# A change to a kernel

A Trainium2 kernel in Tile. Each change is traced through the code before it is run; then its result is given, and at the end why.

## The inputs

From the reference program:

~~~python
D_MODEL = 1024
BATCH = 1
SEQ = 256
DEPTH = 1
DEC_BATCH = 1
DEC_SEQ = 2048
PAST_LEN = 128
GRID_W = 64
HEAD_DIM = 64
RWKV_WIDTH = D_MODEL // 2
RWKV_HEADS = RWKV_WIDTH // HEAD_DIM
ATT_WIDTH = D_MODEL - RWKV_WIDTH
ATT_Q_HEADS = ATT_WIDTH // HEAD_DIM
ATT_KV_HEADS = 2
ATT_GROUP = ATT_Q_HEADS // ATT_KV_HEADS
KV_WIDTH = ATT_KV_HEADS * HEAD_DIM
W_LORA = 64
A_LORA = 64
G_LORA = 128
D_FF = -(-8 * D_MODEL // (3 * 256)) * 256
Q_BLOCK = 128
ROPE_THETA = 10000.0
ROPE_PAIRS = HEAD_DIM // 4
NORM_EPS = 1e-6
LNX_EPS = 64e-5
RWKV_SPLIT = [RWKV_WIDTH, RWKV_WIDTH, RWKV_WIDTH, W_LORA, W_LORA, A_LORA, A_LORA, G_LORA]
RWKV_COLS = int(sum(RWKV_SPLIT))
ATT_SPLIT = [ATT_WIDTH, KV_WIDTH, KV_WIDTH]
IN_COLS = RWKV_COLS + int(sum(ATT_SPLIT))
RWKV_SPLIT_IDX = [int(i) for i in np.cumsum(RWKV_SPLIT)[:-1]]
ATT_SPLIT_IDX = [int(i) for i in np.cumsum(ATT_SPLIT)[:-1]]
kernel_name = 'hybrid_rwkv7_axial_gqa_encoder'
~~~

The reference program's inputs, by name, type and shape:

~~~text
x_prompt: float32 [1, 256, 1024]
x_sample: float32 [1, 2048, 1024]
norm1_g: float32 [1, 1024]
w_in: float32 [1, 1024, 2688]
mu_prev: float32 [1, 1920]
mu_next: float32 [1, 1920]
k_k: float32 [1, 512]
k_a: float32 [1, 512]
r_k: float32 [1, 8, 64]
w0_f: float32 [1, 512]
w_lora_f: float32 [1, 64, 512]
w0_b: float32 [1, 512]
w_lora_b: float32 [1, 64, 512]
a0_f: float32 [1, 512]
a_lora_f: float32 [1, 64, 512]
a0_b: float32 [1, 512]
a_lora_b: float32 [1, 64, 512]
g_lora: float32 [1, 128, 512]
lnx_w: float32 [1, 512]
lnx_b: float32 [1, 512]
q_gain: float32 [1, 64]
k_gain: float32 [1, 64]
w_out: float32 [1, 1024, 1024]
norm2_g: float32 [1, 1024]
ffn_gate: float32 [1, 1024, 2816]
ffn_up: float32 [1, 1024, 2816]
ffn_down: float32 [1, 2816, 1024]
norm_f_g: float32 [1024]
~~~

## The kernel

This version passes the check below. Parts that the changes do not touch are left out, as marked.

~~~python
from contextlib import ExitStack
import numpy as np
import concourse.bass as bass
from concourse import mybir
F32 = mybir.dt.float32
F32R = mybir.dt.float32r
BF16 = mybir.dt.bfloat16
AF = mybir.ActivationFunctionType
ALU = mybir.AluOpType
AX = mybir.AxisListType
PSUM = bass.MemoryType.PSUM
DRAM = bass.MemoryType.DRAM
P = 128
T = 2304
TP = 256
D = 1024
# ... lines 17 to 21 left out
NFF = FF // P
C = 64
NCH = T // C
CDEC = float(np.exp(-0.5))
KBLOCKS = [(0, 256)] + [(256 + 512 * i, 256 + 512 * (i + 1)) for i in range(4)]
# ... lines 27 to 29 left out
CT_ORDER = (12, 13, 14, 4, 0, 8, 15, 16, 17, 18, 19, 20, 5, 1, 9, 6, 2, 10, 7, 3, 11)
NGROUP = 5
E_STEPS = 5
N_EARLY = 2
# ... lines 34 to 42 stand in the diff
    return t + 1 if t < TP else t + 3
PV = {}
_o = 0
for _n, _w in (("mu_prev", 15), ("mu_next", 15), ("k_k", 4), ("k_a", 4), ("r_k", 4), ("w0_f", 4), ("w0_b", 4),
# ... lines 47 to 52 left out
for _n, _w in (("ident", 128), ("gmask_f", 128), ("gmask_b", 128), ("reset", 512), ("bd32", 128), ("bd64", 128),
# ... lines 54 to 57 left out
def const_arrays():
# ... lines 59 to 63 left out
    put("ident", np.eye(P))
# ... lines 65 to 68 left out
    put("reset", np.broadcast_to(np.arange(512) % C != 0, (P, 512)))
# ... lines 70 to 80 left out
class Kern:
    def __init__(self, tc, a, outs, dump=None):
        self.tc, self.nc, self.a, self.o = tc, tc.nc, a, outs
        self.dump = dump or {}
        self.dq = 0
    def ld(self, out, in_):
        self.nc.sync.dma_start(out=out, in_=in_)
# ... lines 88 to 91 left out
    def lda(self, out, in_):
        self.nc.scalar.dma_start(out=out, in_=in_)
    def consts0(self, pool):
        self.ident = pool.tile([P, P], F32, name="ident")
        self.ld(self.ident, self.a["cst"][:, 0:P])
        self.mhalf = pool.tile([P, 16], F32, name="mhalf")
        self.nc.vector.memset(self.mhalf, -0.5)
    def consts(self, pool):
        nc, a = self.nc, self.a
        cst = pool.tile([P, NCONST - P], F32, name="cst")
        self.ld(cst, a["cst"][:, P:])
        self.c = {n: cst[:, lo - P:hi - P] for n, (lo, hi) in CONST_COLS.items() if n != "ident"}
        pv = pool.tile([P, NPV], F32, name="pv")
        self.ld(pv, a["pvec"])
# ... lines 106 to 116 left out
        v.tensor_tensor(out=c0, in0=self.pv["mu_prev"], in1=self.pv["mu_next"], op=ALU.add)
        v.tensor_scalar(out=c0, in0=c0, scalar1=-1.0, scalar2=1.0, op0=ALU.mult, op1=ALU.add)
        v.tensor_scalar(out=new("nk_k", 4), in0=self.pv["k_k"], scalar1=-1.0, scalar2=None, op0=ALU.mult)
        v.tensor_scalar(out=new("hk_a", 4), in0=self.pv["k_a"], scalar1=0.5, scalar2=None, op0=ALU.mult)
        v.tensor_scalar(out=new("ik_a", 4), in0=self.pv["k_a"], scalar1=-0.5, scalar2=1.0, op0=ALU.mult, op1=ALU.add)
# ... lines 122 to 124 left out
    def bcast_row(self, pool, name, src, n):
        t = pool.tile([P, n], F32, name=name)
        self.ld(t, src.rearrange("(o n) -> o n", o=1).broadcast_to([P, n]))
        return t
    def rstd(self, pool, ss, n, scale, eps, tag):
        nc = self.nc
        r = pool.tile([P, n], F32, name=tag, tag=tag, bufs=4)
        nc.gpsimd.tensor_scalar(out=r, in0=ss, scalar1=scale, scalar2=eps, op0=ALU.mult, op1=ALU.add)
        nc.gpsimd.tensor_tensor(out=r, in0=r, in1=self.mhalf[:, :n], op=ALU.pow)
        return r
    def split(self, pool, src, shape, tag, bufs=2, hi_eng="act", lo_eng="dve"):
        nc = self.nc
        hi = pool.tile(shape, F32R, name=tag + "h", tag=tag + "h", bufs=bufs)
        lo = pool.tile(shape, F32R, name=tag + "l", tag=tag + "l", bufs=bufs)
        self.split_into(hi, lo, src, hi_eng, lo_eng)
        return hi, lo
# ... lines 141 to 154 left out
    def row_rstd(self, sb, x_t, junk="junk"):
        junk = sb.tile([P, D], BF16, name="junk", tag=junk, bufs=1)
        ss = sb.tile([P, 1], F32, name="ss", tag="ss", bufs=2)
        self.nc.scalar.activation(out=junk, in_=x_t, func=AF.Square, accum_out=ss)
        return self.rstd(sb, ss, 1, 1.0 / D, 1e-6, "rstd")
    def norm_T(self, sb, ps, x_t, g_bc, hi, lo, j, h=None):
        nc = self.nc
        r = self.row_rstd(sb, x_t)
        h = x_t if h is None else h
        nc.vector.scalar_tensor_tensor(out=h, in0=x_t, scalar=r, in1=g_bc, op0=ALU.mult, op1=ALU.mult)
        for q in range(2):
            tp = ps.tile([P, 4, P], F32, name="tp", tag="tp", bufs=2)
            for i in range(4):
                nc.tensor.transpose(tp[:, i, :], h[:, (q * 4 + i) * P:(q * 4 + i + 1) * P], self.ident)
            self.split_into(hi[:, q * 4:q * 4 + 4, j * P:(j + 1) * P], lo[:, q * 4:q * 4 + 4, j * P:(j + 1) * P], tp)
    def mm3(self, out, ahi, alo, bhi, blo, first, last):
        mm = self.nc.tensor.matmul
        mm(out, ahi, bhi, start=first, stop=False)
        mm(out, ahi, blo, start=False, stop=False)
        mm(out, alo, bhi, start=False, stop=last)
    def load_split(self, sb, src, shape, tag, bufs, raw_bufs, lo_eng="dve"):
# ... lines 176 to 181 left out
    def norm_chunks(self, c0, n, sb, ps):
        chunks = []
        for c in range(c0, c0 + n):
            hi = sb.tile([P, KD, 384], F32R, name="hThi", tag="hThi", bufs=3)
            lo = sb.tile([P, KD, 384], F32R, name="hTlo", tag="hTlo", bufs=3)
            chunks.append((hi, lo))
            for j in range(3):
                t0 = c * 384 + j * P
                if c0:
                    x_t = sb.tile([P, D], F32, name="x_t", tag="x_t", bufs=XB)
                    self.ld(x_t, self.x_rows(t0, P))
# ... lines 193 to 196 left out
    def in_proj(self, c0, chunks, sb, ps):
        nc, a = self.nc, self.a
        rope = None
        for ct in CT_ORDER:
            whi, wlo = self.load_split(sb, a["w_in"][ct].rearrange("p (k n) -> p k n", n=P), [P, KD, P], "wi", 2, 1)
            for c, (hi, lo) in enumerate(chunks, c0):
# ... lines 203 to 226 left out
        for _ in rope:
            yield None
    def qk_rope(self, t0, sb, ps):
# ... lines 230 to 238 left out
        for q, w in ((0, 4), (4, 2)):
            tp = ps.tile([P, 4, P], F32, name="tp", tag="tp", bufs=2)
# ... lines 241 to 276 left out
        w = [e["sb"].tile([P, P], F32, name=n, tag=n, bufs=2) for n in ("wl", "al", "gl")]
# ... lines 278 to 283 left out
    def shift(self, sb, ct, t0, n, tag, bufs=2):
# ... lines 285 to 295 left out
        nc, sb, t0, n = self.nc, e["sb"], e["t0"], e["n"]
# ... lines 297 to 302 left out
    def e_head(self, e, p):
        nc, sb, ps, t0, n = self.nc, e["sb"], e["ps"], e["t0"], e["n"]
# ... lines 305 to 314 left out
        pst = ps.tile([P, 512], F32, name="pa", tag="pa", bufs=1)
        for j in range(nt):
            nc.tensor.matmul(pst[:, 2 * j:2 * j + 2], sq[:, j * P:(j + 1) * P], self.c["hsel"], start=True, stop=True)
        ss = sb.tile([P, 8], F32, name="kss", tag="kss", bufs=2)[:, :2 * nt]
        dve.tensor_scalar(out=ss, in0=pst[:, :2 * nt], scalar1=1e-12, scalar2=None, op0=ALU.max)
# ... lines 320 to 329 left out
        for j in range(nt):
            nc.tensor.matmul(psr[:, j * P:(j + 1) * P], rb[:, j * P:(j + 1) * P], self.ident, start=True, stop=True)
# ... lines 332 to 336 left out
        for j in range(nt):
            nc.tensor.transpose(psv[:, j * P:(j + 1) * P], vs[:, j * P:(j + 1) * P], self.ident)
# ... lines 339 to 342 left out
        e[p] = dict(ks=ks, rs=rs, vs=vs, kkn=kkn, kd=[None, None], thw=e["thw"], ads=e["ads"], sgd=e["sgd"], w=self.e_weights(e, p))
        yield
    def e_dir(self, e, p, d):
        nc, sb, ps, t0, n, bi = self.nc, e["sb"], e["ps"], e["t0"], e["n"], e["bi"]
        act, dve, pool = nc.scalar.activation, nc.vector, nc.gpsimd
        nch, ch0 = n // C, t0 // C
# ... lines 349 to 355 left out
        cv = lambda t: t.rearrange("p (c t) -> p c t", t=C)
        def T(tag, bufs=2, shape=(P, 512)):
            return sb.tile(list(shape), F32, name=tag, tag=tag, bufs=bufs)
# ... lines 359 to 361 left out
        act(out=lw, in_=psu[:, :n], func=AF.Tanh, scale=0.5, bias=self.dv["hw0_" + dn][:, pc])
        yield
        pool.tensor_scalar(out=lw, in0=lw, scalar1=0.5 * CDEC, scalar2=0.5 * CDEC, op0=ALU.mult, op1=ALU.add)
# ... lines 365 to 367 left out
        act(out=ta, in_=psa[:, :n], func=AF.Tanh, scale=0.5, bias=self.dv["ha0_" + dn][:, pc])
        yield
        lv = lw if d == 0 else lw[:, ::-1]
        dve.tensor_tensor_scan(lv, self.c["reset"][:, :n], lv, 0.0, op0=ALU.mult, op1=ALU.add)
        kd = T("kd", 3)[:, :n]
        pool.tensor_scalar(out=kd, in0=ta, scalar1=self.dv["hk_a"][:, pc], scalar2=self.dv["ik_a"][:, pc],
                           op0=ALU.mult, op1=ALU.add)
# ... lines 375 to 377 left out
        act(out=e1[:, :nch, 1 - d:65 - d], in_=cv(lw), func=AF.Exp, scale=-1.0)
        w_in, w_ex = e1[:, :nch, 1 - d:65 - d], e1[:, :nch, d:64 + d]
        b = ta
        pool.tensor_scalar(out=b, in0=ta, scalar1=-0.5, scalar2=-0.5, op0=ALU.mult, op1=ALU.add)
        yield
        act(out=lw, in_=lw, func=AF.Exp)
        pool.tensor_tensor(out=kd, in0=kd, in1=ks, op=ALU.mult)
        q["kd"][d] = kd
# ... lines 386 to 394 left out
        for c in range(nch):
            for h in range(2):
                rows = slice(h * 64, h * 64 + 64)
                nc.tensor.matmul(psU[rows, c * C:(c + 1) * C], bk[rows, c, 0:64], ar[rows, c, 0:64], start=True, stop=True)
        dve.tensor_tensor(out=ar[:, :, 64:128], in0=cv(rs), in1=w_in, op=ALU.mult)
        yield
        dve.tensor_tensor(out=bk[:, :, 64:128], in0=cv(kd), in1=cv(lw), op=ALU.mult)
        lo, hi = (0, TP // C) if t0 < TP else (TP // C, NCH)
        at = ch0 if d == 0 else lo + hi - ch0 - nch
        pool.tensor_scalar(out=self.wc[:, d, p, at:at + nch], in0=e1[:, :nch, 64 - 64 * d][:, ::1 - 2 * d], scalar1=1.0,
                           scalar2=0.0, op0=ALU.mult, op1=ALU.add)
# ... lines 406 to 414 left out
    def e_tail(self, e, p):
        nc, sb, ps, t0, n = self.nc, e["sb"], e["ps"], e["t0"], e["n"]
# ... lines 417 to 421 left out
        kds = q["kd"]
        pool.tensor_tensor(out=kds[0], in0=kds[0], in1=kds[1], op=ALU.add)
        psg = ps.tile([P, 512], F32, name="pc", tag="pc", bufs=1)
        nc.tensor.matmul(psg[:, :n], q["w"][2], q["sgd"], start=True, stop=True)
        gs = sb.tile([P, 512], F32, name="gs", tag="gs", bufs=1)[:, :n]
        act(out=gs, in_=psg[:, :n], func=AF.Copy)
# ... lines 428 to 439 left out
        dve.scalar_tensor_tensor(out=bg, in0=bg, scalar=self.pv["lnx_b"][:, pc], in1=gs, op0=ALU.add, op1=ALU.mult)
        self.st(self.bgd[p][:, ts], bg)
        yield
    def e_phase(self, sb, ps):
        units = []
        for i, blocks in enumerate(RW_READY):
            es = [dict(bi=b, t0=BLOCKS[b][0], n=BLOCKS[b][1] - BLOCKS[b][0], sb=sb, ps=ps) for b in blocks]
            units += [(e, p, i) for p in range(4) for e in es]
        def head(e, p, i):
            while self.projected < (i, p):
                yield
            yield from self.e_head(e, p)
        for _ in head(*units[0]):
            yield
        for i in range(len(units) + 1):
            gens = []
            if i > 0:
                gens.append(self.e_tail(*units[i - 1][:2]))
            if i < len(units):
                gens += [self.e_dir(*units[i][:2], 0), self.e_dir(*units[i][:2], 1)]
            if i + 1 < len(units):
                gens.append(head(*units[i + 1]))
            while gens:
                for g in list(gens):
                    if next(g, g) is g:
                        gens.remove(g)
                yield
    def inv_block(self, bi, d, sb, eng):
# ... lines 468 to 473 left out
        def T(tag, shape, bufs=1):
            return sb.tile(shape, F32, name=tag, tag=tag, bufs=bufs)
# ... lines 476 to 478 left out
        for b in range(2):
            self.ld(n_t[b * nu:(b + 1) * nu], u[:, bl(b), bl(b)])
        tr = "p i j -> p j i"
        n_v = n_t.rearrange(tr) if d == 0 else n_t
        xs = I()[:np_]
        tm = I()[:np_]
        xf = xs.rearrange("p i j -> p (i j)")
# ... lines 486 to 492 stand in the diff
                              in1=xs[:, j:j + 1, :j + 1].broadcast_to(sh), op=ALU.mult)
# ... lines 494 to 500 stand in the diff
            self.st(x[:, bl(b), bl(b)], nat[b * nu:(b + 1) * nu])
        f = "p i j -> p (i j)"
        self.st(self.xpt[d][bi].rearrange("u i j -> u (i j)"), trn[pb * nu:(pb + 1) * nu].rearrange(f))
        self.st(self.xq[d][bi].rearrange("u i j -> u (i j)"), nat[qb * nu:(qb + 1) * nu].rearrange(f))
# ... lines 505 to 507 left out
        self.ld(xq, self.xq[d][bi].rearrange("(g u) q t -> (u q) g t", u=4))
        ops = []
        for u0 in range(0, nu, 32):
            w = min(32, nu - u0)
            upq, xpt = I()[:32, :w], I()[:32, :w]
# ... lines 513 to 519 stand in the diff
            upq, xpt = ops[g0 // 8]
            ps1 = self.inv_psum()
            for g in range(4):
                us = slice((g0 % 8 + g) * 4, (g0 % 8 + g) * 4 + 4)
# ... lines 524 to 535 left out
    def inverses(self, sb):
        self.ready = []
        for bi, d in ((0, 0), (4, 1), (1, 0), (3, 1), (2, 0), (2, 1), (3, 0), (1, 1), (4, 0), (0, 1)):
            eng = self.nc.gpsimd if (bi, d) in INV_POOL else self.nc.vector
            yield from self.inv_block(bi, d, sb, eng)
            self.ready.append((bi, d))
            yield
    def blk(self, c):
        bi = max(i for i in range(len(BLOCKS)) if BLOCKS[i][0] // C <= c)
        return bi, c - BLOCKS[bi][0] // C
    def scan_load(self, step, sb):
        def T(tag, shape, bufs):
            return sb.tile(shape, F32, name=tag, tag=tag, bufs=bufs)
        sav = T("sav", [P, 2, 4, 2, C], 2)
        o = self.sq[step["c"]] = dict(sav=sav, cl=[], bk=[], x=[], bkt=[], v=[])
        for d, c in enumerate(step["c"]):
# ... lines 552 to 555 left out
            for e in range(2):
                rows = slice(e * 64, e * 64 + 64)
                self.ld(cl[rows, e], self.ard[d][bi][:, rows, cs].rearrange("q p t -> p q t"))
            bk = T("bk_", [P, 4, P], 2)
            self.ld(bk, self.bkd[d][bi][:, :, cs].rearrange("q p t -> p q t"))
            x = T("x_", [P, 4, C], 4)
            for e in range(2):
                self.ld(x[e * 64:e * 64 + 64], self.xd[d][gr][:, e, off + j].rearrange("q s t -> s q t"))
            v = self.vtd[bi][j * C:(j + 1) * C, :]
            self.ld(sav[64:128, d].rearrange("p q e c -> p (q e c)"), v)
            for n, t in (("bk", bk), ("cl", cl), ("x", x), ("v", v.rearrange("t (q e c) -> t q e c", e=2, c=C))):
                o[n].append(t)
        o["mrb"] = T("mrb", [C, 2, 4, 2, C], 2)
    def scan_gram(self, step, d, sb, ps):
        nc, dve = self.nc, self.nc.vector
        o = self.sq[step["c"]]
        bk, cl, mrb = o["bk"][d], o["cl"][d], o["mrb"]
        gm = self.c["gmask_" + "fb"[d]]
        psgs = [ps.tile([P, 4, P], F32, name="g", tag="g", bufs=2) for _ in range(2)]
# ... lines 575 to 578 left out
        for e in range(2):
# ... lines 580 to 583 left out
            mr = sb.tile([C, 4, C], F32, name="mr", tag="mr", bufs=2)
            nc.scalar.copy(out=mr, in_=psg[0:64, :, 64:128])
            nc.gpsimd.tensor_tensor(out=mrb[:, d, :, e, :], in0=mr, op=ALU.mult,
                                    in1=gm[0:64, 64:128].rearrange("p (o t) -> p o t", o=1).broadcast_to([64, 4, C]))
    def scan_turn(self, step, sb, ps):
        o = self.sq[step["c"]]
        for bk in o["bk"]:
            psg = ps.tile([P, 4, P], F32, name="g", tag="g", bufs=2)
            for q in range(4):
                self.nc.tensor.transpose(psg[:, q, :], bk[:, q, :], self.ident)
            bkt = sb.tile([P, 4, P], F32, name="bkt", tag="bkt", bufs=3)
            self.nc.scalar.copy(out=bkt, in_=psg)
            o["bkt"].append(bkt)
    def scan_sv(self, step, st, sb):
        sv = sb.tile([P, 2, 4, 2, C], F32, name="sv", tag="sv", bufs=2)
        for d, v in enumerate(self.sq[step["c"]]["v"]):
            self.ld(sv[64:128, d, :, 0, :], v[:, :, 0, :])
            self.ld(sv[0:64, d, :, 1, :], v[:, :, 1, :])
        if st[0] is None:
            st[0] = sb.tile([P, 2, 4, C], F32, name="sc", tag="sc", bufs=2)
# ... lines 604 to 607 left out
        self.nc.gpsimd.tensor_scalar(out=g[64:128, :, 1, :], in0=st[0][64:128].rearrange(f), scalar1=1.0, scalar2=0.0,
                                     op0=ALU.mult, op1=ALU.add)
        st[1] = sv
    def scan_chain(self, step, nxt, sb, ps):
        nc = self.nc
        act, dve = nc.scalar, nc.vector
        st, first = step["st"], step["first"]
        o = self.sq[step["c"]]
        cl, x, sav, mrb, bkt = (o[k] for k in ("cl", "x", "sav", "mrb", "bkt"))
        f = "p d q c -> p (d q) c"
        def T(tag, shape, bufs):
            return sb.tile(shape, F32, name=tag, tag=tag, bufs=bufs)
        if st[1] is None:
            self.scan_sv(step, st, sb)
# ... lines 622 to 626 left out
        ry = T("ry", [P, 2, 4, C], 1)
        act.copy(out=ry, in_=hb)
        yield
        for d, q, e, rows in heads:
            nc.tensor.matmul(hb[rows, d, q, :], x[d][rows, q, :], ry[rows, d, q, :], start=True, stop=True)
# ... lines 632 to 637 stand in the diff
        t = T("st", [P, 2, 4, C], 1)
        dve.tensor_tensor(out=t, in0=hb, in1=st[0], op=ALU.add)
        sc = T("sc", [P, 2, 4, C], 2)
        dve.tensor_tensor(out=sc.rearrange(f), in0=t.rearrange(f), op=ALU.mult, in1=self.wc[:, :, :, step["at"]:step["at"] + 1]
                          .rearrange("p d q o -> p (d q) o").broadcast_to([P, 8, C]))
        st[0] = sc
        psy = ps.tile([P, 2, 4, C], F32, name="g", tag="g", bufs=2)
        for d, q, e, rows in heads:
            nc.tensor.matmul(psy[rows, d, q, :], cl[d][:, e, q, 64:128], sv[:, d, q, e, :], start=d + q == 0, stop=False,
                             skip_group_check=True)
# ... lines 648 to 653 stand in the diff
            y1 = T("y1", [P, 2, 4, C], 1)
            act.copy(out=y1, in_=psy)
            for d, c in enumerate(step["c"]):
# ... lines 657 to 673 stand in the diff
        dve, pool = nc.vector, nc.gpsimd
        t0 = tile * P
        def T(tag, shape, bufs=1):
            return sb.tile(shape, F32, name=tag, tag=tag, bufs=bufs)
        hv = y.rearrange("p k q c -> p (k q) c")
        bc = lambda t: t.rearrange("p (h o) -> p h o", o=1).broadcast_to([P, 8, C])
# ... lines 680 to 705 stand in the diff
        f = "p j e t -> p (j e t)"
        pool.tensor_tensor(out=yo.rearrange(f), in0=yo.rearrange(f), in1=bg.rearrange(f), op=ALU.add)
        for q in range(4):
            self.st(dr(self.yT[q][tile // 6], t0 % 768), half(yo, q))
    def scan(self, back, sb, ps):
        self.yt, self.ydone = {}, {}
        self.hb = ps.tile([P, 2, 4, C], F32, name="hb")
        self.sq = {}
        steps = []
        for lo, hi in ((4, NCH), (0, 4)):
            n = hi - lo
            st = [None, None]
            steps += [dict(c=(lo + i, hi - 1 - i), at=lo + i, st=st, first=2 * i < n) for i in range(n)]
        def load(k):
            if k < len(steps):
                for d, c in enumerate(steps[k]["c"]):
# ... lines 722 to 732 stand in the diff
            self.scan_gram(steps[0], d, sb, ps)
            yield 0.5
        self.scan_turn(steps[0], sb, ps)
        load(1)
        yield 0.5
        for k, step in enumerate(steps):
            last = k + 1 == len(steps)
            chain = self.scan_chain(step, None if last or steps[k + 1]["st"] is not step["st"] else steps[k + 1], sb, ps)
            for d in range(2):
# ... lines 742 to 761 stand in the diff
        kv, raws = {}, {}
        def load(b):
            if b < len(KBLOCKS):
                t0, t1 = KBLOCKS[b]
                w = (t1 - t0) // P
# ... lines 767 to 774 stand in the diff
        for b, (t0, t1) in enumerate(KBLOCKS):
            w = (t1 - t0) // P
            kh = sb.tile([P, w * P], F32R, name=f"kh{b}", tag=f"kh{b}", bufs=1)
            kl = sb.tile([P, w * P], F32R, name=f"kl{b}", tag=f"kl{b}", bufs=1)
            vs = sb.tile([P, w, 2, 64], F32R, name=f"vst{b}", tag=f"vst{b}", bufs=1)
            kd, vr = raws.pop(b)
            tp = ps.tile([P, 4, P], F32, name="as", tag="as", bufs=2)
            for j in range(w):
                nc.tensor.transpose(tp[:, j, :], kd[:, j].rearrange("p a c -> p (a c)"), self.ident)
            self.split_into(kh, kl, tp[:, :w].rearrange("p j t -> p (j t)"))
            self.split_into(vs[:, :, 0, :], vs[:, :, 1, :], vr)
            kv[b] = (kh, kl, vs)
            load(b + 1)
            yield kv
    def att_q(self, g, t0, sb, ps):
# ... lines 790 to 796 stand in the diff
            nc.tensor.transpose(tp[:, h, :], qd[:, h].rearrange("p a c -> p (a c)"), self.ident)
        qs = sb.tile([P, 4, P], F32R, name="qs", tag="qs", bufs=2)
        nc.scalar.copy(out=qs, in_=tp)
        nc.vector.tensor_tensor(out=qs[64:128], in0=tp[64:128], in1=qs[64:128].bitcast(F32), op=ALU.subtract)
        self.att_qs = qs
        yield
    def att_scores(self, qs, t0, kv, sb, ps):
        nc = self.nc
        act, dve, pool = nc.scalar, nc.vector, nc.gpsimd
        parts = [0] if t0 < TP else [1, 2, 3, 4]
        nh = len(parts)
        hw = KBLOCKS[parts[0]][1] - KBLOCKS[parts[0]][0]
        def S(tag, shape, bufs=2):
            return sb.tile(shape, F32, name=tag, tag=tag, bufs=bufs)
        nm = S("nm", [P, 4, 4])[:, :, :nh]
        ls = S("ls", [P, 4, 4])[:, :, :nh]
        pt = {}
        for i in range(nh):
            kh, kl = kv[parts[i]][:2]
            for h in range(4):
# ... lines 817 to 835 stand in the diff
        dve.tensor_tensor(out=f, in0=f, in1=bc(mx), op=ALU.mult)
        for i in range(nh):
# ... lines 838 to 844 stand in the diff
        pt, parts, nk = p
        pso = ps.tile([P, 512], F32, name="ao", tag="ao", bufs=1)
        keys = [(i, k) for i in range(len(parts)) for k in range(nk)]
        def turned(i, k):
# ... lines 849 to 856 stand in the diff
                hl.append(turned(*keys[n + 1]))
            yield
            lhs = kv[parts[i]][2][:, k].rearrange("p a c -> p (a c)")
            for m, t in enumerate(hl[n]):
# ... lines 861 to 863 left out
        o = sb.tile([C, 4, P], F32, name="ov", tag="ov", bufs=2)
        of = o.rearrange("p h q -> p (h q)")
        act.copy(out=of, in_=pso[64:128])
        dve.tensor_tensor(out=of, in0=pso[0:64], in1=of, op=ALU.add)
        for h in range(4):
            hh = g * 4 + h
            store.dma_start(out=self.yT[4 + hh // 2][t0 // 768][(hh % 2) * 64:(hh % 2) * 64 + 64, t0 % 768:t0 % 768 + P],
                            in_=o[:, h, :])
# ... lines 872 to 878 stand in the diff
        for g in heads:
            qg = self.att_q(g, tiles[0] * P, sb, ps)
# ... lines 881 to 886 stand in the diff
                yield
            for _ in kvs:
                yield
            next(qg)
            for n, j in enumerate(tiles):
                qs, qg = self.att_qs, iter(())
# ... lines 893 to 908 stand in the diff
            yield
    def out_ffn(self, b, fsb, sb, ps):
        nc, a = self.nc, self.a
        act, dve, pool = nc.scalar, nc.vector, nc.gpsimd
# ... lines 913 to 923 left out
        def W(src):
            raw = RAW()
            self.ld(raw, src)
            return [t.rearrange("p (k n) -> p k n", n=512) for t in SP(raw)]
        def gain(src):
            t = sb.tile([P, D], F32, name="gain", tag="gain", bufs=1)
            self.ld(t, src.rearrange("(o n) -> o n", o=1).broadcast_to([P, D]))
# ... lines 931 to 933 left out
        for k in range(KD):
            raw = RAW()[:, :768]
            self.ld(raw, self.yT[k][b])
            t = HT([P, 2, 768])
            self.split_into(t[:, 0, :], t[:, 1, :], raw)
            y.append(t)
            if k % 2:
                wo.append(W(a["w_out"][k // 2, 0]))
        xw = []
        for j in range(6):
            t = sb.tile([P, D], F32, name="xw", tag="xw", bufs=6)
            self.ld(t, self.x_rows(b * 768 + j * P, P))
            xw.append(t)
# ... lines 947 to 950 left out
        acc = [ACC() for _ in range(6)]
# ... lines 952 to 954 left out
        for j in range(6):
            dve.tensor_tensor(out=xw[j][:, 0:512], in0=acc[j], in1=xw[j][:, 0:512], op=ALU.add)
# ... lines 957 to 963 left out
        units = [(w, f) for f in range(0, NFF, 2) for w in ("ffn_gate", "ffn_up")]
        raws = {}
        def load(u):
            if u < len(units):
                w, f = units[u]
                raws[u] = RAW(), RAW()
                for i in range(2):
                    self.ld(raws[u][i], a[w][f + i])
        def weights(u):
            r0, r1 = raws.pop(u)
            a11, a12, a21, a22 = r0[:, 0:512], r0[:, 512:], r1[:, 0:512], r1[:, 512:]
            s = sb.tile([P, 4, 512], F32, name="sw", tag="sw", bufs=1)
            pool.tensor_tensor(out=s[:, 0, :], in0=a21, in1=a22, op=ALU.add)
            k4 = lambda t: t.rearrange("p (k n) -> p k n", n=P)
            out = []
            def add(hl):
                for i in range(0, hl[0].shape[-1], 512):
                    out.append([k4(t[:, i:i + 512]) for t in hl])
            add(SP(r0))
# ... lines 983 to 986 left out
            add(SP(s[:, 0:2, :].rearrange("p a n -> p (a n)")))
# ... lines 988 to 990 left out
            add(SP(s[:, 2:4, :].rearrange("p a n -> p (a n)")))
            yield out
            add(SP(a22, "w2", 512, 2))
# ... lines 994 to 996 left out
        def turn(j):
            t, jj = j // 3, j % 3
            for q in range(2):
                tp = ACC().rearrange("p (i t) -> p i t", t=P)
                for i in range(4):
                    nc.tensor.transpose(tp[:, i, :], hs[j][:, (q * 4 + i) * P:(q * 4 + i + 1) * P], self.ident)
                act.copy(out=B[q][t][:, :, jj * P:jj * P + P], in_=tp)
        for j in range(6):
# ... lines 1005 to 1007 left out
            dve.tensor_tensor(out=xw[j][:, 512:1024], in0=acc[j], in1=xw[j][:, 512:1024], op=ALU.add)
            pool.dma_start(out=self.xs[b][j], in_=xw[j])
# ... lines 1010 to 1016 left out
            hs.append(h)
# ... lines 1018 to 1021 left out
            if j == 4:
                wts = [weights(0), weights(1)]
                wt = [next(wts[0])]
                op("b11", B[0][0])
                op("b21", B[1][0])
        def product(acc, x, y_, first):
            for k in range(4):
                for i, (l, r) in enumerate(((0, 0), (0, 1), (1, 0))):
                    nc.tensor.matmul(acc, x[l][:, k, :], y_[r][:, k, :], start=first and k == 0 and i == 0,
                                     stop=k == 3 and i == 2, skip_group_check=True)
        class Unit:
            def __init__(self, u, wt):
                self.up, self.wt = units[u][0] == "ffn_up", wt
                self.A, self.B, self.D, self.E = (None,) * 4
                self.c = sb.tile([P, 4, 384], F32, name="cg", tag="cg", bufs=4)
            def done(self, i, x, fi, ti):
                c = self.c[:, i, :]
                dve.tensor_tensor(out=c, in0=x, in1=c, op=ALU.add)
                if not self.up:
                    th = sb.tile([P, 384], F32, name="th", tag="th", bufs=2)
                    act.activation(out=th, in_=c, func=AF.Tanh, scale=0.5)
                    dve.scalar_tensor_tensor(out=c, in0=th, scalar=1.0, in1=c, op0=ALU.add, op1=ALU.mult)
# ... lines 1044 to 1046 left out
            def steps(self):
                if self.up:
                    self.hp = [sb.tile([P, 768], F32, name="hid", tag="xw", bufs=6) for _ in range(2)]
# ... lines 1050 to 1059 left out
                product(Dk, wt[2], ops["t1"], True)
# ... lines 1061 to 1078 left out
        next(p0)
# ... lines 1080 to 1106 left out
        for _ in p0:
            next(wts[1], None)
        load(2)
        ring = {}
        for u, (w, f) in enumerate(units):
# ... lines 1112 to 1114 left out
            nw = weights(u + 1) if u + 1 < len(units) else iter(())
            if u == 1:
                unit, pr = u1, p1
                for _ in wts[1]:
# ... lines 1119 to 1124 left out
            for _ in pr:
                wn = next(nw, wn)
# ... lines 1127 to 1137 left out
        for n in range(2):
            acc = [ACC() for _ in range(6)]
            order_f = [keep, keep + 2] + list(range(0, keep, 2)) if n == 0 else list(range(0, NFF, 2))
            for fi, f in enumerate(order_f):
# ... lines 1142 to 1144 left out
                else:
                    if f not in hp:
                        hp[f] = HT([P, 2, 768], F32)
                        self.ld(hp[f], self.hd[b][f:f + 2].rearrange("f p t -> p f t"))
                    src = [hp[f][:, i, :] for i in range(2)]
                hs = []
                for i in range(2):
                    t = HT([P, 2, 768])
                    self.split_into(t[:, 0, :], t[:, 1, :], src[i])
                    hs.append(t)
# ... lines 1155 to 1163 left out
                if n == 0 and fi == 3:
                    for j in range(6):
                        xw[j] = sb.tile([P, D], F32, name="xw", tag="xw", bufs=6)
                        self.ld(xw[j], self.xs[b][j])
            ns = slice(n * 512, n * 512 + 512)
            for j in range(6):
                dve.tensor_tensor(out=xw[j][:, ns], in0=acc[j], in1=xw[j][:, ns], op=ALU.add)
# ... lines 1171 to 1178 left out
    def setup_dram(self, dr):
        self.yd = [dr.tile([P, 4, C], F32, name=f"yd{c}") for c in range(NCH)]
        self.yT = [[dr.tile([P, 768], F32, name=f"yT{k}{b}") for b in range(3)] for k in range(KD)]
        ng = [sum((b - a) // C for a, b, g, _ in BLOCKS if g == i) for i in range(NGROUP)]
        nu = [8 * n for n in ng]
        self.xd = [[dr.tile([4, 2, nu[i] // 8, C, C], F32, name=f"xd{d}{i}") for i in range(NGROUP)] for d in range(2)]
# ... lines 1185 to 1187 left out
        nch = [(b - a) // C for a, b, _, _ in BLOCKS]
        self.ard = [[dr.tile([4, P, nch[i] * P], F32, name=f"ard{d}{i}") for i in nb] for d in range(2)]
        self.bkd = [[dr.tile([4, P, nch[i] * P], F32, name=f"bkd{d}{i}") for i in nb] for d in range(2)]
        self.ud = [[dr.tile([4, 2, ng[i], C, C], F32, name=f"ud{d}{i}") for i in range(NGROUP)] for d in range(2)]
# ... lines 1192 to 1195 left out
        self.qd = dr.tile([T, 512], F32, name="qd")
        self.kd = dr.tile([T, 128], F32, name="kd")
        self.xs = [dr.tile([6, P, D], F32, name=f"xs{b}") for b in range(3)]
        self.hd = [dr.tile([NFF, P, 768], F32, name=f"hd{b}") for b in range(3)]
        self.vd = dr.tile([T, 128], F32, name="vd")
# ... lines 1201 to 1212 left out
    def build(self):
        tc, nc = self.tc, self.nc
        with ExitStack() as es:
            dr = es.enter_context(tc.tile_pool(name="dr", bufs=1, space=DRAM))
# ... lines 1217 to 1223 left out
            def run(g):
                for _ in g:
                    pass
            st_c, st_e, st_p1, st_at, st_iv, st_ff = (ExitStack() for _ in range(6))
            cp = st_c.enter_context(tc.tile_pool(name="cp", bufs=1, reuse_waits="tile", side="right"))
            c, sb, ps = pools(st_p1, "in", "left")
            first = [sum(P1_CHUNKS[:i]) for i in range(len(P1_CHUNKS))]
            norms = [self.norm_chunks(c0, n, sb, ps) for c0, n in zip(first, P1_CHUNKS)]
            chunks = [None] * len(first)
            with tc.tile_pool(name="x0", bufs=1, reuse_waits="tile", side="right") as xp:
                self.x0 = [xp.tile([P, D], F32, name=f"x0{j}") for j in range(3 * P1_CHUNKS[0])]
                self.ld(self.x0[0], self.x_rows(0, P))
                self.phase1_consts(c)
                self.consts0(cp0)
                for j in range(1, 3 * P1_CHUNKS[0]):
                    self.ld(self.x0[j], self.x_rows(j * P, P))
                for ch in norms[0]:
# ... lines 1241 to 1247 left out
            for i, c0 in enumerate(first):
                for n, ct in enumerate(self.in_proj(c0, chunks[i], sb, ps)):
                    if ct in (8, 9, 10, 11):
                        self.projected = (i, ct - 8)
                    for _ in range(E_STEPS):
                        next(eg, None)
                    if i + 1 < len(first):
                        chunks[i + 1] = next(norms[i + 1], chunks[i + 1])
            st_p1.close()
            _, asb, aps = pools(st_at, "at", "left")
            back = self.inverses(st_iv.enter_context(tc.tile_pool(name="iv", bufs=1, reuse_waits="tile", side="left")))
            self.inv_psum = lambda: eps.tile([P, 4, P], F32, name="pc", tag="pc", bufs=1)
            next(back)
            att = self.attention(asb, aps)
            def beside(g, rate):
                due = 0.0
                for r in g:
                    if g is eg and len(self.ready) < N_EARLY:
                        next(back)
                    due += rate * (r or 1)
                    while due >= 1:
                        next(att, None)
                        due -= 1
            beside(eg, RATE_E)
            def early():
                while any(b not in self.ready for b in ((0, 0), (4, 1))):
                    next(back)
                    yield 1
            beside(early(), 0.5)
            st_e.close()
# ... lines 1278 to 1288 stand in the diff
            fr = st_ff.enter_context(tc.tile_pool(name="fr", bufs=1, reuse_waits="tile", side="right"))
            c, sb, ps = pools(st_ff, "ff", "left")
            for b in FF_ORDER:
                self.out_ffn(b, fr, sb, ps)
# ... lines 1293 to 1316 left out
def kernel(**inputs):
    import concourse.bacc as _bacc
    import concourse.tile as _tile
    from concourse.bass_utils import run_bass_kernel_spmd as _run
# ... lines 1321 to 1330 left out
~~~

## The check

Each version is built for the chip and then run in the instruction-level simulator with its race detector on. The run must end, and the outputs must be finite and agree with the reference within bounds. A version can fail by a data race, a semaphore race, a deadlock, NaN or inf, wrong values, a read of memory that it has not written, or a refusal by the build. The simulator fills memory that was never written with NaN and refuses most reads of bytes that still belong to an earlier tile. Tile gives a tile its slot at its first write; tiles of one tag take their slots in the order in which the code first writes them, while other ready work may be reordered; a deadlock over slots is found when the kernel is built.

## Change 1, to the kernel above

~~~diff
--- before.py
+++ after.py
@@ -34,9 +34,9 @@
 INV_POOL = ((3, 1), (2, 1), (1, 1), (0, 1))
 FF_ORDER = (1, 0, 2)
 ATT_ORDER = (6, 7, 8, 9, 10, 11, 0, 1, 2, 3, 4, 5, 12, 13, 14, 15, 16, 17)
-AHEAD = 300
-ATT_LAG = 2
+ATT_LAG = 3
 RATE_E, RATE_S = 1.0, 3.45
+FIXED = {mybir.EngineType.PE, mybir.EngineType.DVE, mybir.EngineType.Activation}
 PB, XB, W_BUFS = 22, 2, 4
 ZW = T + 4
 def zcol(t):
@@ -486,7 +486,8 @@
         nc.gpsimd.memset(xf, 0.0)
         nc.gpsimd.memset(xf[:, 0:1024:33], 1.0)
         self.st(x[:, bl(1 - d), bl(d)], self.a["zeros"][:nu].rearrange("p (i j) -> p i j", j=32))
-        yield
+        for _ in range(5):
+            yield
         for j in range(31):
             sh = [np_, 31 - j, j + 1]
             eng.tensor_tensor(out=tm[:, j + 1:, :j + 1], in0=n_v[:, j + 1:, j:j + 1].broadcast_to(sh),
@@ -494,7 +495,7 @@
             eng.tensor_tensor(out=xs[:, j + 1:, :j + 1], in0=xs[:, j + 1:, :j + 1], in1=tm[:, j + 1:, :j + 1], op=ALU.add)
             yield
         xt = n_t
-        nc.vector.tensor_copy(out=xt, in_=xs.rearrange(tr))
+        eng.tensor_copy(out=xt, in_=xs.rearrange(tr))
         nat, trn = (xt, xs) if d == 0 else (xs, xt)
         pb, qb = (0, 1) if d == 0 else (1, 0)
         for b in range(2):
@@ -513,7 +514,7 @@
             self.ld(upq, u[u0:u0 + w, bl(pb), bl(qb)].rearrange("u m q -> m u q"))
             self.ld(xpt, self.xpt[d][bi][u0:u0 + w].rearrange("u m s -> m u s"))
             ops.append((upq, xpt))
-        for _ in range(16):
+        for _ in range(16 if eng is nc.vector else 24):
             yield
         xo = T("xo", [P, 16, 32])
         for g0 in range(0, ng, 4):
@@ -632,6 +633,11 @@
         sg = sav.rearrange("p d q e c -> p (d q) e c")
         act.copy(out=sg[0:64, :, 0, :], in_=hb[0:64].rearrange(f))
         act.copy(out=sg[0:64, :, 1, :], in_=hb[64:128].rearrange(f))
+        y2 = []
+        if not first:
+            for c in step["c"]:
+                y2.append(T("y2", [P, 4, C], 2))
+                self.ld(y2[-1], self.yd[c])
         yield
         for d, q, e, rows in heads:
             nc.tensor.matmul(hb[rows, d, q, :], bkt[d][:, q, rows], sav[:, d, q, e, :], start=True, stop=True)
@@ -648,6 +654,7 @@
         for d, q, e, rows in heads:
             nc.tensor.matmul(psy[rows, d, q, :], mrb[:, d, q, e, :], sav[0:64, d, q, e, :], start=False, stop=d + q == 4,
                              skip_group_check=True)
+        yield
         if nxt is not None:
             self.scan_sv(nxt, st, sb)
         if first:
@@ -657,17 +664,14 @@
                 self.st(self.yd[c], y1[:, d])
         else:
             for d, c in enumerate(step["c"]):
-                y2 = T("y2", [P, 4, C], 2)
-                self.ld(y2, self.yd[c])
                 tile = c // 2
                 if tile not in self.yt:
                     self.yt[tile] = T("yt", [P, 2, 4, C], 2)
                 yt = self.yt[tile]
-                dve.tensor_tensor(out=yt[:, c % 2], in0=psy[:, d], in1=y2, op=ALU.add)
+                dve.tensor_tensor(out=yt[:, c % 2], in0=psy[:, d], in1=y2[d], op=ALU.add)
                 self.ydone[tile] = self.ydone.get(tile, 0) + 1
                 if self.ydone[tile] == 2:
                     self.outs.append(self.scan_out(tile, yt, sb, ps))
-                    next(self.outs[-1])
         yield
     def scan_out(self, tile, y, sb, ps):
         nc = self.nc
@@ -680,26 +684,29 @@
         s1 = T("s1", [P, 8], 2)
         dve.tensor_reduce(out=s1, in_=hv, axis=AX.X, op=ALU.add)
         pool.tensor_scalar(out=s1, in0=s1, scalar1=1.0 / C, scalar2=0.0, op0=ALU.mult, op1=ALU.add)
+        yield
         dve.tensor_tensor(out=hv, in0=hv, in1=bc(s1), op=ALU.subtract)
         sq = T("ysq", [P, 8, C])
         nc.scalar.activation(out=sq, in_=hv, func=AF.Square)
+        yield
         s2 = T("s2", [P, 8], 2)
         dve.tensor_reduce(out=s2, in_=sq, axis=AX.X, op=ALU.add)
         r = self.rstd(sb, s2, 8, 1.0 / C, 64e-5, "r8")
+        yield
         dve.tensor_tensor(out=hv, in0=hv, in1=bc(r), op=ALU.mult)
-        yield
-        pst = ps.tile([P, 2, 2, P], F32, name="g", tag="g", bufs=2)
-        for k in range(2):
-            for j in range(2):
-                nc.tensor.transpose(pst[:, j, k, :], y[:, k, 2 * j:2 * j + 2, :].rearrange("p q c -> p (q c)"), self.ident)
         g = T("yg", [P, 2, 2, P], 1)
         bg = T("ybg", [P, 2, 2, P], 1)
-        yo = T("yo", [P, 2, 2, P], 1)
         half = lambda t, q: t[q % 2 * 64:q % 2 * 64 + 64, q // 2]
         dr = lambda t, t0=t0: t.rearrange("(e c) t -> c e t", e=2)[:, :, t0:t0 + P]
         for q in range(4):
             self.ld(half(g, q), dr(self.gdr[q]))
             self.ld(half(bg, q), dr(self.bgd[q]))
+        yield
+        pst = ps.tile([P, 2, 2, P], F32, name="g", tag="g", bufs=2)
+        for k in range(2):
+            for j in range(2):
+                nc.tensor.transpose(pst[:, j, k, :], y[:, k, 2 * j:2 * j + 2, :].rearrange("p q c -> p (q c)"), self.ident)
+        yo = T("yo", [P, 2, 2, P], 1)
         for j in range(2):
             v = lambda t: t[:, j].rearrange("p e (k t) -> p e k t", k=2)
             dve.tensor_tensor(out=v(yo), in0=pst[:, j].rearrange("p k (e t) -> p e k t", e=2), in1=v(g), op=ALU.mult)
@@ -722,11 +729,16 @@
                     while (BLOCKS[self.blk(c)[0]][2], d) not in self.ready:
                         next(back, None)
                 self.scan_load(steps[k], sb)
+        def norms():
+            while self.outs and next(self.outs[0], self) is self:
+                self.outs.pop(0)
         def rest(k):
             n = 8 if k < 4 else 5
             for i in range(n):
                 next(back, None)
                 yield 1 / n
+                if i % 2 == 1:
+                    norms()
         self.outs = []
         load(0)
         for d in range(2):
@@ -742,20 +754,19 @@
                 next(chain)
                 if not last:
                     self.scan_gram(steps[k + 1], d, sb, ps)
-                for i, r in enumerate(rest(k)):
-                    if d == 0 and i == 2:
-                        for g in self.outs:
-                            next(g, None)
-                        self.outs = []
-                    yield r
+                yield from rest(k)
             next(chain)
-            yield from rest(k)
+            for i, r in enumerate(rest(k)):
+                if i == 2:
+                    next(chain)
+                yield r
             if not last:
                 self.scan_turn(steps[k + 1], sb, ps)
             load(k + 2)
             yield from rest(k)
-        for g in self.outs:
-            next(g, None)
+        while self.outs:
+            norms()
+            yield 0.2
     def att_kv(self, g, sb, ps):
         nc = self.nc
         gs = slice(g * 64, g * 64 + 64)
@@ -767,8 +778,8 @@
                 kd = sb.tile([P, 4, 2, 64], F32, name="kdup", tag="kdup", bufs=1)
                 vr = sb.tile([P, 4, 64], F32, name="vr", tag="vr", bufs=1)[:, :w]
                 for i in range(2):
-                    self.lda(kd[:, :w, i, :], self.kd[t0:t1, gs].rearrange("(j p) c -> p j c", p=P))
-                self.lda(vr, self.vd[t0:t1, gs].rearrange("(j p) c -> p j c", p=P))
+                    self.ld(kd[:, :w, i, :], self.kd[t0:t1, gs].rearrange("(j p) c -> p j c", p=P))
+                self.ld(vr, self.vd[t0:t1, gs].rearrange("(j p) c -> p j c", p=P))
                 raws[b] = kd, vr
         load(0)
         yield kv
@@ -790,7 +801,7 @@
         nc = self.nc
         qd = sb.tile([P, 4, 2, 64], F32, name="qdup", tag="qdup", bufs=2)
         for i in range(2):
-            self.lda(qd[:, :, i, :], self.qd[t0:t0 + P, g * 256:(g + 1) * 256].rearrange("p (h c) -> p h c", c=64))
+            self.ld(qd[:, :, i, :], self.qd[t0:t0 + P, g * 256:(g + 1) * 256].rearrange("p (h c) -> p h c", c=64))
         yield
         tp = ps.tile([P, 4, P], F32, name="as", tag="as", bufs=2)
         for h in range(4):
@@ -817,19 +828,22 @@
                 pss = ps.tile([P, 512], F32, name="as", tag="as", bufs=2)
                 nc.tensor.matmul(pss[:, :hw], qs[:, h, :], kh, start=True, stop=False)
                 nc.tensor.matmul(pss[:, :hw], qs[:, h, :], kl, start=False, stop=True)
+                dve.tensor_reduce(out=nm[:, h, i:i + 1], in_=pss[:, :hw], axis=AX.X, op=ALU.max, negate=True)
+                yield
                 p_ = S("p", [P, 512], PB)
-                with self.tc.high_priority(offset=AHEAD):
-                    dve.tensor_reduce(out=nm[:, h, i:i + 1], in_=pss[:, :hw], axis=AX.X, op=ALU.max, negate=True)
-                    act.activation(out=p_[:, :hw], in_=pss[:, :hw], func=AF.Exp, bias=nm[:, h, i:i + 1],
-                                   accum_out=ls[:, h, i:i + 1])
+                act.activation(out=p_[:, :hw], in_=pss[:, :hw], func=AF.Exp, bias=nm[:, h, i:i + 1],
+                               accum_out=ls[:, h, i:i + 1])
                 pt[h, i] = p_
-                yield
+                if (i, h) != (nh - 1, 3):
+                    yield
         bc = lambda t: t.rearrange("p (h o) -> p h o", o=1).broadcast_to([P, 4, nh])
         mx = S("mx", [P, 4])
         dve.tensor_reduce(out=mx, in_=nm, axis=AX.X, op=ALU.min)
         f = S("f", [P, 4, 4])[:, :, :nh]
         dve.tensor_tensor(out=f, in0=bc(mx), in1=nm, op=ALU.subtract)
         act.activation(out=f, in_=f, func=AF.Exp)
+        self.att_p = (pt, parts, hw // P)
+        yield
         dve.tensor_tensor(out=ls, in0=ls, in1=f, op=ALU.mult)
         dve.tensor_reduce(out=mx, in_=ls, axis=AX.X, op=ALU.add)
         dve.reciprocal(out=mx, in_=mx)
@@ -838,7 +852,6 @@
             for h in range(4):
                 t = pt[h, i][:, :hw]
                 pool.tensor_scalar(out=t, in0=t, scalar1=f[:, h, i:i + 1], scalar2=1.0, op0=ALU.mult, op1=ALU.mult)
-        self.att_p = (pt, parts, hw // P)
     def att_values(self, g, t0, kv, p, sb, ps, store):
         nc = self.nc
         act, dve = nc.scalar, nc.vector
@@ -849,8 +862,7 @@
             tp = ps.tile([P, 4, P], F32, name="at", tag="at", bufs=2)
             for h in range(4):
                 nc.tensor.transpose(tp[:, h, :], pt[h, i][:, k * P:(k + 1) * P], self.ident)
-            with self.tc.high_priority(offset=AHEAD):
-                return self.split(sb, tp.rearrange("p h q -> p (h q)"), [P, 512], "pt", bufs=3)
+            return self.split(sb, tp.rearrange("p h q -> p (h q)"), [P, 512], "pt", bufs=3)
         hl = [turned(*keys[0])]
         for n, (i, k) in enumerate(keys):
             if n + 1 < len(keys):
@@ -872,7 +884,7 @@
         yield
     def attention(self, sb, ps, heads=(0, 1), tiles=ATT_ORDER):
         nc = self.nc
-        pend = []
+        pend, norm = [], iter(())
         def half():
             while pend and next(pend[0], self) is self:
                 pend.pop(0)
@@ -881,6 +893,7 @@
             next(qg)
             kvs = self.att_kv(g, sb, ps)
             kv = next(kvs)
+            next(norm, None)
             while pend:
                 half()
                 half()
@@ -893,16 +906,24 @@
                 if n + 1 < len(tiles):
                     qg = self.att_q(g, tiles[n + 1] * P, sb, ps)
                 units = 4 if j * P < TP else 16
-                for u, _ in enumerate(self.att_scores(qs, j * P, kv, sb, ps)):
+                sc = self.att_scores(qs, j * P, kv, sb, ps)
+                for u in range(units):
+                    next(sc)
+                    half()
                     if u in (0, units - 3):
                         next(qg, None)
-                    half()
                     yield
                     half()
+                    if u == 1:
+                        next(norm, None)
+                    next(sc)
+                next(norm, None)
+                norm = sc
                 if not pend:
                     pend.append(iter(range(2 * ATT_LAG + 1)))
                 last = (g, j) == (heads[-1], tiles[-1])
                 pend.append(self.att_values(g, j * P, kv, self.att_p, sb, ps, nc.scalar if last else nc.sync))
+        next(norm, None)
         while pend:
             half()
             half()
@@ -1278,11 +1299,11 @@
             with ExitStack() as st:
                 c, sb, ps = pools(st, "sc", "right")
                 self.inv_psum = lambda: ps.tile([P, 4, P], F32, name="g", tag="g", bufs=2)
-                with tc.manual_schedule(engines={mybir.EngineType.PE}):
+                with tc.manual_schedule(engines=FIXED):
                     beside(self.scan(back, sb, ps), RATE_S)
             run(back)
             st_iv.close()
-            with tc.manual_schedule(engines={mybir.EngineType.PE}):
+            with tc.manual_schedule(engines=FIXED):
                 run(att)
             st_at.close()
             st_c.close()
~~~

### Trace

1. The hunks, in order.
- Constants: `ATT_LAG` goes from 2 to 3, `AHEAD` goes, and `FIXED` names PE, DVE and Activation.
- `inv_block`: five yields for one, `eng.tensor_copy` for xt, and 24 waits on the pool path.
- `scan_chain`: tag "y2" (2 bufs) is loaded one segment earlier, a yield comes after the psy matmuls (tag "g", 2 bufs), and the early `next(self.outs[-1])` goes.
- `scan_out`: four yields; pst and yo move behind the loads.
- `scan`: `norms()` advances only the head of `self.outs`; seg 4 of the chain runs at i == 2 of the third rest.
- `att_kv`, `att_q`: loads move from the scalar queue to the sync queue.
- `att_scores`, `att_values`, `attention`: the max and Exp are split by a yield, normalisation is deferred as `norm`, and priorities go.
- `build`: `manual_schedule(engines=FIXED)` twice, so DVE and ACT keep code order too.

2. `inv_block`. `eng.tensor_copy(out=xt, in_=xs.rearrange(tr))` has SBUF on both sides (xt is n_t), so the pool may run it. The Trainium skill's PSUM page bars GpSimd only from PSUM. The extra yields move only code order. This closes.

3. y2. Are its bytes stored before the earlier load? The first non-first image step is i = 16, with c = (20, 19). yd[20] was stored at i = 15 by d = 1 and yd[19] at i = 15 by d = 0, both in an earlier segment 4. In the short range, step i = 2 has c = (2, 1), stored at i = 1. Two tiles per step in two slots are consumed in the same step's segment 4, before the next segment 2.

4. Generator counts in attention. With nh = 4 there are 16 units of two `next(sc)` each. The last Exp has no yield after it, so the same call sets `self.att_p` before `pend.append(...)`. With nh = 1 there are 4 units. The counts agree.

5. Can `att_values` read p before the deferred scaling? `next(norm, None)` runs at u == 1 of the following tile, after four `half()` calls. A fresh pend starts with range(7), so the values begin at the eighth half. The scaling precedes them in code. The yields in lines 861 to 863 are unseen; either one or two per key still allows this start.

6. Slots of p: 22. Part 0 of tile n is released by the transposes of key 3. With a lag of 7 and about two halves per key this is half 12, while the 23rd p is asked for at half 14. The exact margin rests on unseen lines, so no fault is claimed here.

7. psy across its new yield. It holds one of two "g" slots during two rest trips. `norms()` can allocate pst in the other slot and evacuates it in the same call. The inverse psum's holding time is in left-out lines.

8. yt: `self.yt[tile] = T("yt", [P, 2, 4, C], 2)`, two slots. Who frees them, and when? Its last read is the transposes in `scan_out`, which now stand after four yields, so they run at a generator's fifth `next`.
Image steps with m = k - 16 use c = (20+m, 19-m). At m = 1, c = 21 completes tile 10 (A) and c = 18 completes tile 9 (B). Both are appended in segment 4 of k = 17. At m = 2, c = 22 and 17 need new yt tiles for tiles 11 and 8, so both A and B must be free.

9. Count `norms()` calls between those two segment 4s. For k >= 4, n = 5 and calls come at i = 1 and 3. Segment 4 runs at i == 2 of rest 3. After it: one call in rest 3, two in rest 4. In the next step: two for d = 0, two for d = 1, one in rest 3 at i = 1. That is 8.
A takes calls 1 to 4 at its yields. Call 5 transposes A, ends it and runs B's first stage. Calls 6, 7 and 8 are B's stages two to four. B's transposes are call 9, which comes after the segment 4 of m = 2 in code.

10. So the DVE add into yt for tile 8 waits for B's slot, while DVE is in FIXED and can run nothing past it. Can PE, also in code order, still reach call 9? psy holds only one "g" slot, and B's multiply by r on DVE was call 7, so the transposes themselves could run. What remains is PE work in between, from `next(att)`.

11. Between segment 4 and call 9, `rest` yields twice (i = 2 and i = 3), each adding 3.45/5 = 0.69 to `due`. `beside` starts at due = 0.0. The prologue adds 1.5 × 3.45 = 5.175, each step adds 13.8, and before segment 4 the current step adds 10.35 + 1.38. The total is 16.905 + 13.8k.
- k = 18: 265.305 to 266.685, one att step.
- k = 20: 292.905 to 294.285, two att steps.
- k = 26 and k = 30 also give two.

12. One att step is harmless where the value matmul uses a split issued before the block: the score matmul has a free "as" slot. With two steps there are four halves. The first step turns key x, and its split has the low half on DVE (`lo_eng="dve"`), queued behind the blocked yt add. The second step reaches the matmul of key x, which needs that low half. With two yields per key the order is turn x, mm x-1, turn x+1, mm x; with one yield per key it arrives no later. PE stops there, ahead of B's transposes.

13. The cycle: DVE yt add → slot of B → PE transposes at call 9 → PE value matmul of key x → DVE split → behind the yt add. Could the list of values be idle at k = 20? It could if pend sits in its range(7) filler or at a last key, for instance; k = 26 and k = 30 repeat the case. Attention has roughly 560 steps, so it should still be live then. Before the change only PE was fixed, so the DVE split could pass the waiting add.

14. The moved loads stay on hardware descriptor queues, and completion is tracked by the scheduler, so no race follows from them. The last normalisation of each head is drained by `next(norm, None)` before pend is emptied.

15. Weighing: no unwritten read and no illegal operand turned up. The yt slot cycle under the fixed DVE order is met while the schedule is built. Its uncertain part is where attention stands at k = 20, 26 and 30. The forecast is a deadlock over the yt slot.

Verdict before the run: it deadlocks (chance of passing: 23 in 100).

### Result

The version deadlocked.

~~~text
DeadlockException: Deadlock detected!
Tile bk__19956 (needed by I-19957, InstDMACopy from kernel.py::87) is waiting for a slot of tag 'bk_' (without tag= or offset=, a tile's tag is its name) of pool 'sc' (bufs=2); all of that tag's slots are held by bk__19429, bk__19438.
Tile x__20451 (needed by I-20452, InstDMACopy from kernel.py::87) is waiting for a slot of tag 'x_' (without tag= or offset=, a tile's tag is its name) of pool 'sc' (bufs=4); all of that tag's slots are held by x__19431, x__19440, x__19958, x__19967.
Tile yg_20645 (needed by I-20647, InstDMACopy from kernel.py::87) is waiting for a slot of tag 'yg' (without tag= or offset=, a tile's tag is its name) of pool 'sc' (bufs=1); all of that tag's slots are held by yg_19850.
Tile ybg_20646 (needed by I-20648, InstDMACopy from kernel.py::87) is waiting for a slot of tag 'ybg' (without tag= or offset=, a tile's tag is its name) of pool 'sc' (bufs=1); all of that tag's slots are held by ybg_19851.
Tile qdup_21094 (needed by I-21095, InstDMACopy from kernel.py::87) is waiting for a slot of tag 'qdup' (without tag= or offset=, a tile's tag is its name) of pool 'at' (bufs=2); all of that tag's slots are held by qdup_19905, qdup_20497.
Tile yt_19879 (needed by I-19880, InstTensorTensor from kernel.py::671) is waiting for a slot of tag 'yt' (without tag= or offset=, a tile's tag is its name) of pool 'sc' (bufs=2); all of that tag's slots are held by yt_18821, yt_19877.
Tile y2_20175 (needed by I-20176, InstDMACopy from kernel.py::87) is waiting for a slot of tag 'y2' (without tag= or offset=, a tile's tag is its name) of pool 'sc' (bufs=2); all of that tag's slots are held by y2_19675, y2_20173.
Tile cl_20446 (needed by I-20447, InstDMACopy from kernel.py::87) is waiting for a slot of tag 'cl' (without tag= or offset=, a tile's tag is its name) of pool 'sc' (bufs=4); all of that tag's slots are held by cl_19426, cl_19435, cl_19953, cl_19962.
[cut]
~~~

## Trying a fix

Steps 8 to 13 found it: `yt_19879` is the later tile of its step, `yt_19877` its partner, `yt_18821` the predecessor awaiting transposes. The message is cut. The repair must put those transposes before segment 4; `norms()` at `i > 1` does so without another slot.

~~~diff
--- before.py
+++ after.py
@@ -738,5 +738,5 @@
                 next(back, None)
                 yield 1 / n
-                if i % 2 == 1:
+                if i > 1:
                     norms()
         self.outs = []
~~~

With n = 5 there are three calls per rest, hence twelve between segment 4s, all outside the span in which psy waits. The second transposes come at call 9, in the first direction's rest, so both yt slots are free in code order. Buffer totals stay unchanged. The risk is the denser DVE and PE order beside attention, an inverse PSUM tile held over left-out lines, or a hidden slot cycle; none is evident, so passing is likelier. Chance of passing: 74 in 100.

The patched version passed the check.

The run confirms that the draining of the pair before the next segment 4 suffices here (not run on a chip); it does not show which instruction held the first build. The patch cures the fault. It gives up the call at i = 1 and the wider spacing: twelve calls per step, one trip apart within a rest. "The repair must put those transposes before segment 4": a third "yt" slot would also break this wait.

## Why change 1 failed

`FIXED` keeps DVE and PE in code order, so a slot's last reader on one of them has to come, in code, before the write that needs the slot. The exception is a reader on another engine than the write, when neither the reader nor anything that its engine must run first depends on that write or on work queued behind it. The rule comes from the code and the message. Before the change only PE was fixed, and the transposes were reached at a generator's second `next`, in the next step's first rest. The PE work that needed DVE is likely attention or inverse work; no printed line settles which.

On a chip. The build stops while the instructions are being ordered, so no program exists and nothing reaches a chip.

The trace in hindsight. The forecast was right. Steps 8 and 9 decided it; their count of 8 calls stands.

Step 11: "10.35 + 1.38" takes three rests before segment 4; two precede it, 6.9 + 1.38, so the total is 13.455 + 13.8k. "k = 18 … one att step" is two (261.855 to 263.235); k = 20, 26 and 30 give one. Among even k from 18 to 30, two fall at 18, 24 and 28. Steps 13 and 15 inherit "k = 20, 26 and 30".

Step 10: "What remains is PE work in between, from `next(att)`" overlooks the `next(back, None)` at i = 3. Its "B's multiply by r on DVE was call 7" is also off: that line opens stage four, so it is call 8, which still precedes the add.

Steps 5, 6, 7 and 12 rested partly on left-out lines. The patched version passed with the counts of "p" and "g" slots unchanged, so neither deadlocks there.

To carry over. When engines are put in fixed code order and a slot's last reader moves behind more yields, count the generator calls between the two uses of that slot and check that the release precedes the next first write in code.
